# A change to a kernel

A Trainium2 kernel in Tile. Each change is traced through the code before it is run; then its result is given, and at the end why.

## The inputs

From the reference program:

~~~python
D_MODEL = 1024
BATCH = 1
SEQ = 512
DEPTH = 2
GRID_W = 64
CTX_LEN = 256
EXPAND = 2
D_INNER = EXPAND * D_MODEL
HG_HEAD_DIM = 128
HG_HEADS = D_INNER // HG_HEAD_DIM
HG_STREAMS = 5
FT_GROUPS = 8
FT_GROUP_DIM = D_INNER // FT_GROUPS
CHUNK = 64
N_MIXERS = 2
N_HGRN = (DEPTH + 1) // 2
N_FOURIER = DEPTH // 2
EPS = 1e-6
kernel_name = "hgrn2_fnet_interleaved_prefix_dit"
_drawn_inputs = setup_inputs
def setup_inputs(seed: int = 0) -> dict:
    key = jax.random.key(seed)
    ks = jax.random.split(key, 14)
    D, E = D_MODEL, D_INNER
    nrm = jax.random.normal
    return {
        'x': nrm(ks[0], (BATCH, SEQ, D), jnp.float32),
        'c': nrm(ks[1], (BATCH, D), jnp.float32),
        'ctx': nrm(ks[2], (BATCH, CTX_LEN, D), jnp.float32),
        'c_ctx': nrm(ks[3], (D,), jnp.float32),
        'ada_w': nrm(ks[4], (DEPTH, D, 3 * D), jnp.float32) * (0.5 * D ** -0.5),
        'ada_b': nrm(ks[5], (DEPTH, 3 * D), jnp.float32) * 0.01,
        'norm_g': 1.0 + 0.05 * nrm(ks[6], (DEPTH, D), jnp.float32),
        'hg_w_in': nrm(ks[7], (N_HGRN, D, HG_STREAMS * E), jnp.float32) * D ** -0.5,
        'hg_lb_logits': 0.5 * nrm(ks[8], (N_HGRN + 1, 2, E), jnp.float32),
        'hg_norm_g': 1.0 + 0.05 * nrm(ks[9], (N_HGRN, HG_HEAD_DIM), jnp.float32),
        'hg_w_out': nrm(ks[10], (N_HGRN, E, D), jnp.float32) * E ** -0.5,
        'ft_w_in': nrm(ks[11], (N_FOURIER, D, 2 * E), jnp.float32) * D ** -0.5,
        'ft_w_out': nrm(ks[12], (N_FOURIER, E, D), jnp.float32) * E ** -0.5,
        'final_g': 1.0 + 0.05 * nrm(ks[13], (D,), jnp.float32),
    }
def setup_inputs(seed=0):
    import zlib
    import numpy as np
    out = dict(_drawn_inputs(seed))
    spreads = {}
    factors = {'ctx': 8.0,
     'c_ctx': 8.0,
     'ada_b': 5.662,
     'norm_g': 3.503,
     'hg_lb_logits': 7.273,
     'hg_norm_g': 5.146}
    for name, (base, spread) in spreads.items():
        noise = np.random.default_rng([zlib.crc32(name.encode()), seed]).standard_normal(out[name].shape)
        drawn = base * np.exp(spread * noise) if base else spread * noise
        out[name] = __import__('jax').numpy.asarray(drawn.astype(out[name].dtype))
    for name, factor in factors.items():
        out[name] = (out[name] * factor).astype(out[name].dtype)
    return out
~~~

## The kernel

This version passes the check below. Parts that the changes do not touch are left out, as marked.

~~~python
from contextlib import ExitStack
import concourse.bass as bass
import concourse.tile as tile
from concourse import mybir
from concourse._compat import with_exitstack
F32 = mybir.dt.float32
F32R = mybir.dt.float32r
U8 = mybir.dt.uint8
AF = mybir.ActivationFunctionType
ALU = mybir.AluOpType
PSUM = bass.MemoryType.PSUM
P = 128
D = 1024
KT = D // P
T = 512
NT = T // P
TC = 256
NTC = TC // P
NH = 16
NG = 8
NF = 258
EPS = 1e-6
def view(t, off, dims):
    return bass.AP(t.tensor, t.offset + off, [t.ap[0]] + dims)
@with_exitstack
def hgrn_fourier_kernel(ctx: ExitStack, tc: tile.TileContext, a):
    nc = tc.nc
    v, s, g, pe = nc.vector, nc.scalar, nc.gpsimd, nc.tensor
    pc = ctx.enter_context(tc.tile_pool(name="pc", bufs=1))
    pw = ctx.enter_context(tc.tile_pool(name="pw", bufs=3))
    py = ctx.enter_context(tc.tile_pool(name="py", bufs=1))
    pd = ctx.enter_context(tc.tile_pool(name="pd", bufs=1, space=bass.MemoryType.DRAM))
    st_h = ExitStack()
    ph = st_h.enter_context(tc.tile_pool(name="ph", bufs=1))
    pp = ctx.enter_context(tc.tile_pool(name="pp", bufs=1, space=PSUM))
    def psum(tag, bufs, name):
        return pp.tile([P, 512], F32, tag=tag, name=name, bufs=bufs)
    def psP(name):
        return psum("P", 4, name)
    def psG(name):
        return psum("G", 2, name)
    def psM(name):
        return psum("M", 2, name)
    def split(hi, lo, src):
        s.activation(hi, src, AF.Copy)
        v.tensor_tensor(out=lo, in0=src, in1=hi.bitcast(F32), op=ALU.subtract)
    class Weights:
        def __init__(self, specs):
            self.specs, self.raw, self.parts = specs, [], []
        def loaded(self, n):
            while len(self.raw) <= min(n, len(self.specs) - 1):
                src, shape, _ = self.specs[len(self.raw)]
                j = len(self.raw)
                if src is None:
                    self.raw.append(None)
                    continue
                raw = pw.tile(shape, F32, tag="wr", name=f"wr{j}")
                nc.sync.dma_start(out=raw, in_=src)
                self.raw.append(raw)
        def halves(self, n):
            while len(self.parts) <= min(n, len(self.specs) - 1):
# ... lines 62 to 64 left out
                if j in pieces:
                    both = pw.tile([P, 2, KT // 2, P], F32R, tag="wh" if pieces[j] % 2 else "wl", name=f"wp{j}")
                    hi, lo = both[:, 0], both[:, 1]
                elif j == 3:
                    hi, lo = (p0.tile(shape, F32R, tag=f"junk{b}", name=f"wz{b}") for b in range(2))
                else:
                    hi = pw.tile(shape, F32R, tag="wh", name=f"wh{j}")
                    lo = pw.tile(shape, F32R, tag="wl", name=f"wl{j}")
                src = self.raw[j]
                if fold is not None:
                    src = fold(self, j)
                split(hi, lo, src)
                self.parts.append((hi, lo))
        def get(self, n):
            if n in pieces and pieces[n] < 5:
                self.halves(min(n + 4, n + 6 - pieces[n]))
            else:
                self.halves(n + 2 if n + 2 in pieces else n + 1)
            self.loaded(n + 3)
            return self.parts[n]
    def mm3(out, lh, ll, rh, rl, first, last):
        pe.matmul(out, lh, rh, start=first, stop=False)
        pe.matmul(out, lh, rl, start=False, stop=False)
        pe.matmul(out, ll, rh, start=False, stop=last)
    st_start = ExitStack()
    p0 = st_start.enter_context(tc.tile_pool(name="p0", bufs=1))
    ident = pc.tile([P, P], F32, name="ident")
    nc.sync.dma_start(out=ident, in_=a["ident"])
    vrow = p0.tile([P, P], F32, name="vrow")
    nc.sync.dma_start(out=vrow[:65, :], in_=a["vecs"])
    lrow = p0.tile([32, 2, P], F32, name="lrow")
    nc.sync.dma_start(out=lrow, in_=a["lbl"].rearrange("l r c -> r l c"))
    xs = p0.tile([P, NT + NTC, D], F32, name="xs")
    wa = {}
    def ada_load(d):
        wa[d] = []
        for j in range(2):
            h = KT // 2
            if d < 4:
                w = ph.tile([P, h, 256], F32, tag=f"t{2 * d + j}", name=f"wa{d}_{j}")
            else:
                w = p0.tile([P, h, 256], F32, name=f"wa{d}_{j}")
            nc.sync.dma_start(out=w, in_=a["ada_a"][d][:, j * h:(j + 1) * h, :])
            wa[d].append(w)
# ... lines 109 to 111 left out
    masks = pc.tile([P, 4, P], U8, name="masks")
    near_m = pc.tile([P, 32], U8, name="near_m")
    own_m = pc.tile([P, 32], F32, name="own_m")
    ones = pc.tile([P, 256], F32, name="ones")
    v.memset(ones, 1.0)
    ones_r = p0.tile([P, P], F32R, name="ones_r")
    v.tensor_copy(ones_r, ones[:, :P])
    nhalf = pc.tile([P, 8], F32, name="nhalf")
    g.memset(nhalf, -0.5)
    def keep_warm(n, name):
        wp = psG(name)
        for j in range(n):
            pe.matmul(wp, ones_r, view(ones_r, 0, [[0, 4], [1, P]]), start=True, stop=True)
# ... lines 125 to 127 left out
    vcol = pc.tile([P, 65], F32, name="vcol")
    v.tensor_copy(vcol, vp[:, :65])
    bp1 = pc.tile([P, 32], F32, name="bp1")
    v.tensor_scalar(out=bp1, in0=vcol[:, 16:48], scalar1=1.0, scalar2=None, op0=ALU.add)
    ngc = vcol[:, 64:65]
    lmx = p0.tile([32, P], F32, name="lmx")
    v.tensor_tensor(out=lmx, in0=lrow[:, 0, :], in1=lrow[:, 1, :], op=ALU.max)
    le = p0.tile([32, 2, P], F32, name="le")
    v.tensor_tensor(out=le, in0=lrow, in1=lmx.unsqueeze(1).broadcast_to([32, 2, P]), op=ALU.subtract)
    s.activation(le, le, AF.Exp)
    sgc = pc.tile([P, 16], F32, name="sgc")
    s.activation(sgc, vcol[:, 0:16], AF.Sigmoid)
    sel = p0.tile([P, 2], F32, name="sel")
# ... lines 141 to 143 left out
    scol = pc.tile([P, 2, KT], F32, name="scol")
    v.tensor_tensor(out=scol.rearrange("p a k -> p (a k)"), in0=vcol[:, 0:16], in1=sgc, op=ALU.mult)
    spad = p0.tile([P, KT, 32], F32, name="spad")
    g.memset(spad, 0.0)
    v.tensor_copy(spad[:, :, 0:2], scol.rearrange("p a k -> p k a"))
    v.tensor_tensor(out=lmx, in0=le[:, 0, :], in1=le[:, 1, :], op=ALU.add)
    v.reciprocal(lmx, lmx)
    v.tensor_tensor(out=lmx, in0=le[:, 0, :], in1=lmx, op=ALU.mult)
    lbc = pc.tile([P, 32], F32, name="lbc")
    omlb = pc.tile([P, 32], F32, name="omlb")
    def lower_bounds():
        lp = psM("lp")
        pe.transpose(lp[:, :32], lmx, ident[:32, :32])
        v.tensor_copy(lbc, lp[:, :32])
        v.tensor_scalar(out=omlb, in0=lbc, scalar1=-1.0, scalar2=1.0, op0=ALU.mult, op1=ALU.add)
    def rstd_of(ss, n, width, pool, name):
        r = pool.tile([P, n], F32, tag=f"rs{width}", name=f"rstd_{name}", bufs=4)
        g.tensor_scalar(out=r, in0=ss, scalar1=1.0 / width, scalar2=EPS, op0=ALU.mult, op1=ALU.add)
        g.tensor_tensor(out=r, in0=r, in1=nhalf[:, :n], op=ALU.pow)
        return r
    N = T + TC
    hlh = ph.tile([P, KT, N], F32R, name="hlh")
    hll = ph.tile([P, KT, N], F32R, name="hll")
    tiled = [t.rearrange("p k (n e c) -> p k e n c", e=2, c=P) for t in (hlh, hll)]
    mix = [None] * 4
    hlat = ([hlh[:, k, :T] for k in range(KT)], [hll[:, k, :T] for k in range(KT)])
    hctx = ([hlh[:, k, T:] for k in range(KT)], [hll[:, k, T:] for k in range(KT)])
    acol = pc.tile([P, KT, 2], F32, name="acol")
    bcol = pc.tile([P, KT, 2], F32, name="bcol")
    ss = p0.tile([P, NT + NTC], F32, name="ss")
    junk = [None, None]
    def square(n):
        if n < 2 or n == NT:
            for b in range(2):
                junk[b] = (p0 if n < NT else ph).tile([P, D], F32, tag=f"junk{b}" if n < NT else f"t{b}", name=f"junk{n}_{b}")
        if n % 2:
            v.scalar_tensor_tensor(out=junk[1], in0=xs[:, n, :], scalar=1.0, in1=xs[:, n, :], op0=ALU.mult, op1=ALU.mult,
                                   accum_out=ss[:, n:n + 1])
        else:
            s.activation(junk[0], xs[:, n, :], AF.Square, accum_out=ss[:, n:n + 1])
    def normalize(n):
        rst = rstd_of(ss[:, n:n + 1], 1, D, p0, f"x{n}")
        v.tensor_scalar(out=xs[:, n, :], in0=xs[:, n, :], scalar1=rst, scalar2=None, op0=ALU.mult)
    mcol = {}
    def ada_mm(d):
        rp = psM(f"rp{d}")
        for k in range(KT):
            j = 32 * (k % 4)
            pe.matmul(rp[j:j + 32, :256], spad[:, k, :], wa[d][k // 4][:, k % 4, :], start=(k < 4), stop=(k >= 4))
        row = p0.tile([P, 256], F32, tag="row", name=f"row{d}", bufs=2)
        s.activation(row, rp[:, :256], AF.Copy)
        mcol[d] = row
    def ada_cols(d):
        mp = psM(f"mp{d}")
        for h in range(2):
            pe.matmul(mp[:, h * 2:h * 2 + 2], mcol[d][:, h * P:(h + 1) * P], sel, start=True, stop=True)
        v.tensor_scalar(out=acol[:, d, :], in0=mp[:, 2:4], scalar1=bp1[:, 8 + d:9 + d],
                        scalar2=vcol[:, 48 + d:49 + d], op0=ALU.add, op1=ALU.mult)
        v.tensor_scalar(out=bcol[:, d, :], in0=mp[:, 0:2], scalar1=vcol[:, 16 + d:17 + d], scalar2=None, op0=ALU.add)
    turned = {}
    def turn(d, e):
        n0, n1 = ((0, NT), (NT, NT + NTC))[e]
        tp = turned[d, e] = psG(f"tp{d}_{e}")
        for n in range(n0, n1):
            pe.transpose(tp[:, (n - n0) * P:(n - n0 + 1) * P], xs[:, n, d * P:(d + 1) * P], ident)
    def modulate(d, e):
        n0, n1, th, tl = ((0, NT, *hlat), (NT, NT + NTC, *hctx))[e]
        w = (n1 - n0) * P
        tp = turned[d, e]
        s.activation(th[d], tp[:, :w], AF.Identity, scale=acol[:, d, e:e + 1], bias=bcol[:, d, e:e + 1])
        h32 = xs[:, n0:n1, d * P:(d + 1) * P]
        t3 = tp[:, :w].rearrange("p (n c) -> p n c", c=P)
        if e == 0 and d % 2:
            s.activation(h32, t3, AF.Identity, scale=acol[:, d, e:e + 1], bias=bcol[:, d, e:e + 1])
        else:
            v.tensor_scalar(out=h32, in0=t3, scalar1=acol[:, d, e:e + 1], scalar2=bcol[:, d, e:e + 1],
                            op0=ALU.mult, op1=ALU.add)
        v.tensor_tensor(out=tl[d].rearrange("p (n c) -> p n c", c=P), in0=h32,
                        in1=th[d].bitcast(F32).rearrange("p (n c) -> p n c", c=P), op=ALU.subtract)
    specs = []
    at = {}
    pieces = {}
    def spec(key, src, shape, fold=None):
        at[key] = len(specs)
        specs.append((src, shape, fold))
    def fold_piece(w, j):
        p = pieces[j]
        w.loaded(j - p + 1)
        f1, f2 = w.raw[j - p], w.raw[j - p + 1]
        a11, a12, a21, a22 = f1[:, :4], f1[:, 4:], f2[:, :4], f2[:, 4:]
        if p == 2:
            g.tensor_tensor(out=a21, in0=a21, in1=a22, op=ALU.add)
            g.tensor_tensor(out=a11, in0=a21, in1=a11, op=ALU.subtract)
        elif p == 4:
            g.tensor_tensor(out=a21, in0=a22, in1=a11, op=ALU.subtract)
        elif p == 5:
            g.tensor_tensor(out=a12, in0=a12, in1=a11, op=ALU.subtract)
        return (a11, a12, a11, a21, a21, a12, a22)[p]
    def head_specs(i):
        if i < 2:
            for st in (1, 2):
                spec(("w", i, st), a["hg_w"][i, st], [P, KT, P])
        else:
            for p in range(7):
                pieces[len(specs)] = p
                spec(("f", i, p), a["hg_w"][i, 1 + p] if p < 2 else None, [P, KT, P], fold_piece)
        for st in (0, 3):
            spec(("w", i, st), a["hg_w"][i, st], [P, KT, P])
    for pr in range(NH // 2):
        head_specs(2 * pr)
        for b in range(2):
            spec(("v", pr, b), a["hg_v"][pr, b], [P, 4, 256])
        head_specs(2 * pr + 1)
    for k in range(16):
        spec(("o0", 0, k), a["hg_wout"][k], [P, D])
    for k in range(13):
        spec(("o0", 1, k), a["hg_wout"][k], [P, D])
    def fold_sum(w, j):
        w.loaded(j + 1)
        eo = ph.tile([P, KT, P], F32, tag="hc11", name=f"eo{j}")
        v.tensor_tensor(out=eo, in0=w.raw[j], in1=w.raw[j + 1], op=ALU.add)
        return eo
    def fold_diff(w, j):
        eo = ph.tile([P, KT, P], F32, tag="hc11", name=f"eo{j}")
        v.tensor_tensor(out=eo, in0=w.raw[j - 1], in1=w.raw[j], op=ALU.subtract)
        return eo
    EARLY = 3
    zl = [(gr, sl) for gr in range(NG) for sl in range(2)]
    for j in range(EARLY):
        spec(("z",) + zl[j], a["ft_w"][zl[j][0], 2 + zl[j][1]], [P, KT, P])
    for gr in range(NG):
        spec(("u", gr, 0), a["ft_w"][gr, 0], [P, KT, P], fold_sum)
        spec(("u", gr, 1), a["ft_w"][gr, 1], [P, KT, P], fold_diff)
        for j in range(max(EARLY, 2 * gr + 2), min(16, 2 * gr + 4)):
            spec(("z",) + zl[j], a["ft_w"][zl[j][0], 2 + zl[j][1]], [P, KT, P])
    def fold_gate(w, j):
        v.tensor_tensor(out=w.raw[j], in0=w.raw[j], in1=gates[1], op=ALU.mult)
        return w.raw[j]
    for k in range(16):
        spec(("o1", k), a["ft_wout"][k], [P, D], fold_gate)
    W = Weights(specs)
    FIRST = (1, 2, 0, 3)
    with tc.manual_schedule(engines={mybir.EngineType.PE, mybir.EngineType.Activation, mybir.EngineType.DVE}):
        first = {}
        def product(j, k):
            st = FIRST[j]
            if k == 0:
                first[st] = psP(f"first{st}")
            mm3(first[st], W.parts[j][0][:, k, :], W.parts[j][1][:, k, :], hlat[0][k], hlat[1][k], k == 0, k == KT - 1)
        W.loaded(0)
        ada_load(1)
        ada_load(2)
        W.loaded(1)
        ada_load(3)
        ada_load(4)
        W.loaded(2)
        for d in range(5, KT):
            ada_load(d)
        W.loaded(3)
        for n in range(NTC):
            nc.sync.dma_start(out=xs[:, NT + n, :], in_=a["ctx"][n * P:(n + 1) * P, :])
        mraw = p0.tile([P, 5, P], F32, name="mraw")
        nc.sync.dma_start(out=mraw, in_=a["masks"][:, :5, :])
        keep_warm(24, "warm1")
        for n in range(NT):
            square(n)
        for n in range(NT):
            normalize(n)
        ada_mm(0)
        keep_warm(3, "warm2")
        todo = {2: [(0, 0), (1, 0)], 3: [(0, 1), (1, 1), (2, 0), (2, 1)]}
        for d in range(KT):
# ... lines 316 to 333 left out
        for j in range(3):
            product(j, KT - 2)
        for n in range(NT, NT + NTC):
            normalize(n)
        for j in range(3):
            product(j, KT - 1)
        g.tensor_copy(masks, mraw[:, 1:])
        for t, src in ((own_m, ident), (near_m, mraw[:, 0, :])):
            msum = p0.tile([P, 32], F32, tag="msum", name=f"msum{t.name}", bufs=2) if t is near_m else own_m
            g.tensor_tensor(out=msum, in0=src[:, 0:32], in1=src[:, 32:64], op=ALU.add)
            for j in (64, 96):
                g.tensor_tensor(out=msum, in0=msum, in1=src[:, j:j + 32], op=ALU.add)
            if t is near_m:
                g.tensor_copy(near_m, msum)
        for d in range(2):
            turn(d, 1)
        for d in range(KT):
            modulate(d, 1)
            product(3, d)
            if d + 2 < KT:
                turn(d + 2, 1)
    st_start.close()
    grow = [pd.tile([1, D], F32, name=f"grow{j}") for j in range(2)]
    gates = [None, None]
    yd = [pd.tile([P, T], F32, name=f"yd{i}") for i in range(13)]
    a1 = pc.tile([P, KT], F32, name="a1")
    b1 = pc.tile([P, KT], F32, name="b1")
    st_hgrn = ExitStack()
    sp = st_hgrn.enter_context(tc.tile_pool(name="sp", bufs=1))
    def mixes():
        for t in range(4):
            mix[t] = [ph.tile([P, KT // 2, N // 2], F32R, tag=f"t{2 * t + b}", name=f"mix{t}_{b}") for b in range(2)]
        for k in range(KT // 2):
            whole = []
            for e, tag in enumerate(("ar", "acc")):
                t = sp.tile([P, D], F32, tag=tag, name=f"whole{k}_{e}")
                kk = 4 * e + k
                g.tensor_tensor(out=t[:, :N], in0=hlh[:, kk, :].bitcast(F32), in1=hll[:, kk, :].bitcast(F32), op=ALU.add)
                w = t[:, :N].rearrange("p (n e c) -> p e n c", e=2, c=P)
                whole += [w[:, 0], w[:, 1]]
            b11, b12, b21, b22 = whole
            yield
            g.tensor_tensor(out=b22, in0=b22, in1=b12, op=ALU.subtract)
            g.tensor_tensor(out=b12, in0=b12, in1=b11, op=ALU.subtract)
            g.tensor_tensor(out=b11, in0=b22, in1=b11, op=ALU.add)
            g.tensor_tensor(out=b21, in0=b21, in1=b11, op=ALU.subtract)
            yield
            for t, src in ((2, b22), (0, b12), (1, b11), (3, b21)):
                split(*(mix[t][b][:, k, :].rearrange("p (n c) -> p n c", c=P) for b in range(2)), src)
                if t in (0, 3):
                    yield
    def ada_rest():
        todo = [(j, k) for j in range(4) for k in range(KT)]
        raws = []
        def fetch():
            if len(raws) < len(todo):
                j, k = todo[len(raws)]
                raw = sp.tile([P, D], F32, tag="ar", name=f"ar{j}_{k}")
                nc.sync.dma_start(out=raw, in_=a["ada_r"][j, k])
                raws.append(raw)
        fetch()
        for j in (0, 1, 2, 3):
            acc = sp.tile([P, D], F32, tag="acc", name=f"acc{j}")
            if j in (0, 3):
                v.memset(acc, 0.0)
                nc.sync.dma_start(out=acc[0:1, :], in_=a["brow"][(0 if j == 0 else 1):(1 if j == 0 else 2), :])
            for k in range(KT):
                yield
                raw = raws[j * KT + k]
                if k == 0 and j in (1, 2):
                    s.activation(acc, raw, AF.Copy, scale=scol[:, 0, k:k + 1])
                else:
                    s.activation(raw, raw, AF.Copy, scale=scol[:, 0, k:k + 1])
                    g.tensor_tensor(out=acc, in0=raw, in1=acc, op=ALU.add)
                fetch()
            yield
            if j in (0, 3):
                for h in range(2):
                    q = psM(f"gtp{j}_{h}")
                    pe.matmul(q, ones[:, :P], acc[:, h * 512:(h + 1) * 512], start=True, stop=True)
                    s.activation(acc[0:1, h * 512:(h + 1) * 512], q[0:1, :], AF.Copy)
                nc.sync.dma_start(out=grow[0 if j == 0 else 1], in_=acc[0:1, :])
            else:
                q = psM(f"gtp{j}")
                for d in range(KT):
                    pe.matmul(q[:, d:d + 1], acc[:, d * P:(d + 1) * P], ones[:, 0:1], start=True, stop=True)
                if j == 1:
                    v.tensor_tensor(out=b1, in0=q[:, :KT], in1=vcol[:, 32:40], op=ALU.add)
                else:
                    v.tensor_tensor(out=a1, in0=q[:, :KT], in1=bp1[:, 24:32], op=ALU.add)
                    v.tensor_tensor(out=a1, in0=a1, in1=vcol[:, 56:64], op=ALU.mult)
    LAST = 13
    vt_of = {}
    ys = []
    rr = sp.tile([P, 2, TC], F32, name="rr")
    v.memset(rr, 1.0)
    def proj_v(pr):
        vt = sp.tile([P, NT + NTC, 256], F32, tag="vt", name=f"vt{pr}", bufs=2)
        vt_of[pr] = vt
        hl = [W.get(at["v", pr, b]) for b in range(2)]
        for m in range(0, NT + NTC, 2):
            ps_ = psP(f"vps{pr}_{m}")
            for i in range(2):
                n = m + i
                (th, tl), n0 = (hlat, n) if n < NT else (hctx, n - NT)
                for k in range(KT):
                    wh, wl = hl[k // 4]
                    lh, ll = th[k][:, n0 * P:(n0 + 1) * P], tl[k][:, n0 * P:(n0 + 1) * P]
                    mm3(ps_[:, i * 256:(i + 1) * 256], lh, ll, wh[:, k % 4, :], wl[:, k % 4, :], k == 0, k == KT - 1)
                if i == 0:
                    yield None
            s.activation(vt[:, m:m + 2, :].rearrange("p a b -> p (a b)"), ps_, AF.Copy)
            yield None
    def lat_proj(ps_, wh, wl, th, tl):
        for k in range(KT):
            mm3(ps_, wh[:, k, :], wl[:, k, :], th[:, k, :], tl[:, k, :], k == 0, k == KT - 1)
            if k == KT // 2 - 1:
                yield None
    def proj(i):
        ff = sp.tile([P, 2, N], F32, tag="ff", name=f"ff{i}", bufs=2)
        z4 = sp.tile([P, 4, T], F32, tag="z4", name=f"z4_{i}", bufs=2)
        def gate(st):
            col = (st - 1) * NH + i
            s.activation(ff[:, 2 - st, :], ff[:, 2 - st, :], AF.Identity, scale=omlb[:, col:col + 1], bias=lbc[:, col:col + 1])
            s.activation(z4[:, 1 + st, :], ff[:, 2 - st, :T], AF.Identity, scale=-1.0, bias=1.0)
        q = sp.tile([P, T], F32, tag="q", name=f"q{i}", bufs=2)
        zs = sp.tile([P, T], F32, tag="zs", name=f"zs{i}", bufs=2)
        def silu(pl, dst):
            s.activation(dst, pl, AF.Sigmoid)
            v.tensor_tensor(out=dst, in0=pl, in1=dst, op=ALU.mult)
            if dst is q:
                v.tensor_tensor(out=z4[:, 0:2, :], in0=ff[:, :, :T], in1=q.unsqueeze(1).broadcast_to([P, 2, T]), op=ALU.mult)
        if i == 0:
            for st in (1, 2):
                s.activation(ff[:, 2 - st, :T], first[st], AF.Sigmoid)
            for st in (1, 2):
                wh, wl = W.get(at["w", i, st])
                pcx = psG(f"pfc{st}")
                for k in range(KT):
                    mm3(pcx[:, :TC], wh[:, k, :], wl[:, k, :], hctx[0][k], hctx[1][k], k == 0, k == KT - 1)
                s.activation(ff[:, 2 - st, T:], pcx[:, :TC], AF.Sigmoid)
                gate(st)
            silu(first[0], q)
            silu(first[3], zs)
            W.get(at["w", i, 3])
            yield scan(i, ff, z4, q, zs)
            return
        if i == 1:
            for st in (1, 2):
                wh, wl = W.get(at["w", i, st])
                pl = psP(f"pf{i}_{st}")
                yield from lat_proj(pl, wh, wl, hlh[:, :, :T], hll[:, :, :T])
                s.activation(ff[:, 2 - st, :T], pl, AF.Sigmoid)
                yield None
                pcx = psP(f"pfc{i}_{st}")
                for k in range(KT):
                    mm3(pcx[:, :TC], wh[:, k, :], wl[:, k, :], hctx[0][k], hctx[1][k], k == 0, k == KT - 1)
                s.activation(ff[:, 2 - st, T:], pcx[:, :TC], AF.Sigmoid)
                gate(st)
                yield None
        else:
            yield from blocks(i, ff, gate)
        for st, dst in ((0, q), (3, zs)):
            wh, wl = W.get(at["w", i, st])
            pl = psP(f"pq{i}_{st}")
            yield from lat_proj(pl, wh, wl, hlh[:, :, :T], hll[:, :, :T])
            silu(pl, dst)
            if st == 0:
                yield None
            else:
                yield scan(i, ff, z4, q, zs)
    def blocks(i, ff, gate):
        base = at["f", i, 0]
        nh = N // 2
        def out(st, half):
            return ff[:, 2 - st].rearrange("p (n e c) -> p e n c", e=2, c=P)[:, half]
        def tri(t):
            return t[:, :nh].rearrange("p (n c) -> p n c", c=P)
        def prod(p, rhs):
            acc = psP(f"px{i}_{p}")
            hi, lo = W.get(base + p)
            for k in range(KT // 2):
                mm3(tri(acc), hi[:, k, :], lo[:, k, :], rhs(0, k), rhs(1, k), k == 0, k == KT // 2 - 1)
            return acc
        def block(kh, half):
            return lambda b, k: tiled[b][:, kh * 4 + k, half]
        def mixed(t):
            return lambda b, k: mix[t][b][:, k, :].rearrange("p (n c) -> p n c", c=P)
        def kept(acc, name):
            c = sp.tile([P, nh], F32, tag="cc", name=f"{name}{i}", bufs=2)
            s.activation(c, acc[:, :nh], AF.Copy)
            return c
        def add(eng, dst, x, y):
            eng.tensor_tensor(out=dst, in0=x, in1=y, op=ALU.add)
        u = kept(prod(0, block(0, 0)), "u")
        yield None
        add(v, out(1, 0), tri(prod(1, block(1, 0))), tri(u))
        yield None
        add(v, u, prod(2, mixed(1))[:, :nh], u)
        yield None
        c5 = kept(prod(3, mixed(0)), "c5")
        add(g, out(1, 1), tri(u), tri(c5))
        yield None
        add(v, u, prod(4, mixed(2))[:, :nh], u)
        add(g, out(2, 1), tri(u), tri(c5))
        yield None
        add(v, out(1, 1), tri(prod(5, block(1, 1))), out(1, 1))
        s.activation(ff[:, 1, :], ff[:, 1, :], AF.Sigmoid)
        gate(1)
        yield None
        add(v, out(2, 0), tri(prod(6, mixed(3))), tri(u))
        s.activation(ff[:, 0, :], ff[:, 0, :], AF.Sigmoid)
        gate(2)
        yield None
    def scan(i, ff, z4, q, zs):
        vc = (i % 2) * P
        st = sp.tile([P, 2, NT, P], F32, tag="st", name=f"st{i}")
        kct = sp.tile([P, 4, P], F32, tag="os", name=f"kct{i}")
        def ctx_decay():
            v.tensor_tensor_scan(out=rr[:, 1, TC - 2::-1], data0=ff[:, 1, N - 1:T:-1], data1=ones[:, :TC - 1],
                                 initial=1.0, op0=ALU.mult, op1=ALU.mult)
            v.tensor_tensor_scan(out=rr[:, 0, 1:TC], data0=ff[:, 0, T:N - 1], data1=ones[:, :TC - 1],
                                 initial=1.0, op0=ALU.mult, op1=ALU.mult)
            s.activation(ff[:, :, T:], ff[:, :, T:], AF.Identity, scale=-1.0, bias=1.0)
            v.tensor_tensor(out=ff[:, :, T:], in0=ff[:, :, T:], in1=rr, op=ALU.mult)
        def ctx_turn():
            tp = psM(f"ctp{i}")
            for e in range(2):
                for n in range(NTC):
                    b = e * 2 + n
                    pe.transpose(tp[:, b * P:(b + 1) * P], ff[:, 1 - e, T + n * P:T + (n + 1) * P], ident)
            s.activation(kct.rearrange("p a b -> p (a b)"), tp, AF.Copy)
        def ctx_state():
            vt = vt_of[i // 2]
            sps = psM(f"s0_{i}")
            for e in range(2):
                for n in range(NTC):
                    pe.matmul(sps[:, e * P:(e + 1) * P], kct[:, e * 2 + n, :], vt[:, NT + n, vc:vc + P],
                              start=(n == 0), stop=(n == NTC - 1))
            s.activation(st[:, 0, 0, :], sps[:, :P], AF.Copy)
            s.activation(st[:, 1, NT - 1, :], sps[:, P:2 * P], AF.Copy)
        extra = {1: ctx_decay, 3: ctx_turn, 6: ctx_state}
        am = sp.tile([P, NT, P], F32, tag="am", name=f"am{i}")
        def side(h):
            kk = sp.tile([P, T], F32, tag="kk", name=f"kk{i}_{h}", bufs=2)
            s.activation(view(kk, 0, [[2 * h, T // (2 * h)], [h, 2], [1, h]]),
                         view(z4, 2 * T, [[2 * h, T // (2 * h)], [T + h, 2], [1, h]]), AF.Copy)
            return kk
        def sums(srcs):
            gp = psM(f"cs{i}")
            for e, src in enumerate(srcs):
                for j in range(4):
                    pe.matmul(gp[32 * j:32 * j + 32, e * P:(e + 1) * P], ones[:, :32],
                              view(src, 32 * j, [[P, NT], [1, 32]]), start=True, stop=True)
            return [view(gp, e * P, [[32, NT], [1, 32]]) for e in range(2)]
        def level_mask(lev):
            return masks[:, lev - 1, :].unsqueeze(1).broadcast_to([P, NT, P])
        ks = sp.tile([P, T], F32, tag="kk", name=f"ks{i}", bufs=2)
        v.tensor_tensor(out=ks, in0=z4[:, 2, :], in1=z4[:, 3, :], op=ALU.add)
        v.tensor_tensor(out=ks, in0=ks, in1=q, op=ALU.mult)
        pn = sp.tile([P, T], F32, tag="kk", name=f"pn{i}", bufs=2)
# ... lines 595 to 598 left out
        for lev in range(7):
# ... lines 600 to 615 left out
            if lev == 0:
                own, near = sums((ks, pn))
                amc = sp.tile([P, NT, 32], F32, tag="amc", name=f"amc{i}")
                v.tensor_tensor(out=amc, in0=own, in1=own_m.unsqueeze(1).broadcast_to([P, NT, 32]), op=ALU.mult)
                v.copy_predicated(amc, near_m.unsqueeze(1).broadcast_to([P, NT, 32]), near)
                for j in range(4):
                    c = slice(32 * j, 32 * j + 32)
                    s.activation(am[c, :, c], amc[c], AF.Copy)
            if lev < 6:
                kk = side(2 * h)
            if lev > 0:
                g3 = gp.rearrange("p (n t) -> p n t", n=NT)
                if lev >= 5:
                    for j in range(0, P, h):
                        c = slice(j, j + h)
                        o = slice(j ^ h, (j ^ h) + h)
                        s.activation(am[c, :, o], g3[c, :, o], AF.Copy)
                else:
                    v.copy_predicated(am, level_mask(lev), g3)
            tn = sp.tile([P, 2, nb // 2], F32, tag=f"tt{lev}", name=f"tt{i}_{lev}")
# ... lines 636 to 643 left out
        kt = [sp.tile([P, 3, P], F32, tag="kk", name=f"kt{i}_{e}", bufs=2) for e in range(2)]
        for e in range(2):
            tp = psM(f"ktp{i}_{e}")
            for n in range(3):
                c0 = (n + e) * P
                pe.transpose(tp[:, n * P:(n + 1) * P], z4[:, 2 + e, c0:c0 + P], ident)
            s.activation(kt[e].rearrange("p a b -> p (a b)"), tp[:, :3 * P], AF.Copy)
        yield
        for e in range(2):
# ... lines 653 to 666 left out
        os_ = sp.tile([P, NT, P], F32, tag="os", name=f"os{i}")
        oss = sp.tile([P, NT], F32, tag="oss", name=f"oss{i}", bufs=2)
# ... lines 669 to 672 left out
        for n in range(NT):
            s.activation(os_[:, n, :], op[:, n * P:(n + 1) * P], AF.Copy, scale=r[:, n:n + 1])
        yield
        tp = psM(f"otp{i}")
        for n in range(NT):
            pe.transpose(tp[:, n * P:(n + 1) * P], os_[:, n, :], ident)
        y = py.tile([P, T], F32, tag="y" if i < LAST else f"y{i}", name=f"y{i}")
# ... lines 680 to 683 left out
    acc0 = {}
    def acc_of(m, hf):
        if (m, hf) not in acc0:
            acc0[m, hf] = (psP, psP, psG, psM)[m](f"o0a{m}_{hf}")
        return acc0[m, hf]
    back = [(k, 0) for k in range(LAST)], [(k, 1) for k in range(LAST)]
    got = {}
    def y_fetch(k, r, ahead):
        n = back[r].index((k, r))
        for kk, _ in back[r][:n + 1 + ahead]:
            if (kk, r) not in got:
                t = got[kk, r] = (fp if r else sp).tile([P, 256], F32, tag="yr" if r else "cc", name=f"yr{r}_{kk}",
                                                        bufs=3 if r else 2)
                nc.sync.dma_start(out=t, in_=yd[kk][:, r * 256:(r + 1) * 256])
        return got[k, r]
    def y_parts(k, r, late=True):
        y2 = (fp if late else sp).tile([P, 2, 256], F32R, tag="o0y" if late else "q", name=f"o0y{r}_{k}", bufs=2)
        src = ys[k][:, r * 256:(r + 1) * 256] if k >= LAST else y_fetch(k, r, 2 if late else 1)
        split(y2[:, 0], y2[:, 1], src)
        return y2
    def out0_step(k, y2, w, m, hf, first, last):
        c, cm = slice(hf * 512, hf * 512 + 512), slice((m % 2) * P, (m % 2) * P + P)
        mm3(acc_of(m, hf), y2[:, 0, cm], y2[:, 1, cm], w[0][:, c], w[1][:, c], first, last)
    def out0_early():
        for k in range(LAST):
            w = W.get(at["o0", 0, k])
            y2 = y_parts(k, 0, False)
            for m in range(2):
                for hf in range(2):
                    out0_step(k, y2, w, m, hf, k == 0, False)
            yield
    def out0_late():
        for k in range(LAST, 16):
            w = W.get(at["o0", 0, k])
            for r in range(2):
                y2 = y_parts(k, r)
                for m in (2 * r, 2 * r + 1):
                    for hf in range(2):
                        out0_step(k, y2, w, m, hf, r == 1 and k == LAST, r == 0 and k == 15)
            yield
        held = []
        for k in range(LAST):
            held.append((k, y_parts(k, 1), W.get(at["o0", 1, k])))
            if k == LAST - 2:
                continue
            for m, hfs in ((2, (0, 1)), (3, (0,)), (3, (1,))) if k == LAST - 1 else ((2, (0, 1)), (3, (0, 1))):
                for kk, y2, w in held:
                    for hf in hfs:
                        out0_step(kk, y2, w, m, hf, False, kk == LAST - 1)
            held = []
            yield
    def projections():
        for pr in range(NH // 2):
            yield from proj(2 * pr)
            yield from proj_v(pr)
            yield from proj(2 * pr + 1)
    scans = []
    side_work = ada_rest()
    mix_work = mixes()
    step = 0
    def advance():
        while scans:
            try:
                next(scans[0])
                return
            except StopIteration:
                scans.pop(0)
    for made in projections():
        advance()
        if made is not None:
            scans.append(made)
        step += 1
        next(mix_work, None)
        if step > 30 and step % 3 == 0:
            next(side_work, None)
    filler = out0_early()
    for k in range(LAST):
        advance()
        next(filler)
    while scans:
        advance()
    for _ in side_work:
        pass
    st_hgrn.close()
    st_h.close()
    fp = ctx.enter_context(tc.tile_pool(name="fp", bufs=1))
    ph = ctx.enter_context(tc.tile_pool(name="ph1", bufs=1))
    x1 = fp.tile([P, NT, D], F32, name="x1")
    ss1 = fp.tile([P, 2 * NT], F32, name="ss1")
    xn = [[fp.tile([P, D], F32R, tag=f"xn{n}_{b}", name=f"xn{n}_{b}") for b in range(2)] for n in range(NT)]
    h1h = ph.tile([P, KT, T], F32R, tag="hlh", name="h1h")
    h1l = ph.tile([P, KT, T], F32R, tag="hll", name="h1l")
    tabs, dg = [], [None] * NT
    def table(n):
        traw = pw.tile([P, 2, NF], F32, tag="wr", name=f"traw{n}")
        nc.sync.dma_start(out=traw, in_=a["tab"][:, n])
        tab = fp.tile([P, 2, 2, NF], F32R, tag=f"tb{n}", name=f"tab{n}")
        split(tab[:, :, 0, :], tab[:, :, 1, :], traw)
        tabs.append(tab)
    for n in range(NT):
        nc.sync.dma_start(out=x1[:, n, :], in_=a["x"][n * P:(n + 1) * P, :])
    for j in range(2):
        gates[j] = fp.tile([P, D], F32, tag=f"gate{j}", name=f"gate{j}")
        nc.sync.dma_start(out=gates[j], in_=grow[j].broadcast_to([P, D]))
    def residual(n, acc):
        for hf in range(2):
            c = slice(hf * 512, hf * 512 + 512)
            t = fp.tile([P, 512], F32, tag="jk", name=f"res{n}_{hf}", bufs=2)
            v.tensor_tensor(out=t, in0=acc[hf], in1=gates[0][:, c], op=ALU.mult)
            v.tensor_tensor(out=x1[:, n, c], in0=x1[:, n, c], in1=t, op=ALU.add)
    def sum_sq(dst, col, src, name):
        for hf in range(2):
            c = slice(hf * 512, hf * 512 + 512)
            jk = fp.tile([P, 512], F32, tag="jk", name=f"{name}{hf}", bufs=2)
            s.activation(jk, src[:, c], AF.Square, accum_out=dst[:, 2 * col + hf:2 * col + hf + 1])
        tot = fp.tile([P, 1], F32, tag="tot", name=f"{name}t", bufs=2)
        v.tensor_tensor(out=tot, in0=dst[:, 2 * col:2 * col + 1], in1=dst[:, 2 * col + 1:2 * col + 2], op=ALU.add)
        return rstd_of(tot, 1, D, fp, name)
    def tail0(n, acc):
        residual(n, acc)
        r = sum_sq(ss1, n, x1[:, n, :], f"x1_{n}")
        dg[n] = fp.tile([P, P], F32, tag="dg", name=f"dg{n}", bufs=2)
        v.tensor_scalar(out=dg[n], in0=ident, scalar1=r, scalar2=None, op0=ALU.mult)
        s.activation(xn[n][0], x1[:, n, :], AF.Copy, scale=r)
        v.scalar_tensor_tensor(out=xn[n][1], in0=x1[:, n, :], scalar=r, in1=xn[n][0].bitcast(F32),
                               op0=ALU.mult, op1=ALU.subtract)
    def turn1(d, r):
        tp = (psP if r == 0 else psM)(f"h1t{d}_{r}")
        for m in range(2):
            pe.matmul(tp[:, m * P:(m + 1) * P], x1[:, 2 * r + m, d * P:(d + 1) * P], dg[2 * r + m], start=True, stop=True)
        c = slice(r * 256, (r + 1) * 256)
        s.activation(h1h[:, d, c], tp[:, :256], AF.Identity, scale=a1[:, d:d + 1], bias=b1[:, d:d + 1])
        h32 = fp.tile([P, 256], F32, tag="jk", name=f"h132_{d}_{r}", bufs=2)
        if r == 0:
            s.activation(h32, tp[:, :256], AF.Identity, scale=a1[:, d:d + 1], bias=b1[:, d:d + 1])
        else:
            v.tensor_scalar(out=h32, in0=tp[:, :256], scalar1=a1[:, d:d + 1], scalar2=b1[:, d:d + 1],
                            op0=ALU.mult, op1=ALU.add)
        v.tensor_tensor(out=h1l[:, d, c], in0=h32, in1=h1h[:, d, c].bitcast(F32), op=ALU.subtract)
    dft = ph.tile([P, 2, 4, P], F32R, tag="hc10", name="dft")
    def channel_table():
        draw = pw.tile([P, 4, P], F32, tag="wr", name="draw")
        nc.sync.dma_start(out=draw, in_=a["dft"])
        split(dft[:, 0], dft[:, 1], draw)
    def acc_row(m):
        return [acc0[m, hf] for hf in range(2)]
# ... lines 830 to 841 left out
    def z_act(key, zp):
        j = (2 * key[0] + key[1]) % 4
        zz = (ph if j == 3 else fp).tile([P, T], F32, tag="hc00" if j == 3 else f"zz{j}", name=f"zz{key[0]}_{key[1]}")
        s.activation(zz, zp, AF.Sigmoid)
        v.tensor_tensor(out=zz, in0=zp, in1=zz, op=ALU.mult)
        zs_of[key] = zz
    def z_full(key):
        wh, wl = W.get(at[("z",) + key])
        zp = psP(f"zp{key[0]}_{key[1]}")
        for k in range(KT):
            mm3(zp, wh[:, k, :], wl[:, k, :], h1h[:, k, :], h1l[:, k, :], k == 0, k == KT - 1)
        z_act(key, zp)
    def z_half(zp, wp, r):
        c = slice(r * 256, (r + 1) * 256)
        for k in range(KT):
            mm3(zp[:, c], wp[0][:, k, :], wp[1][:, k, :], h1h[:, k, c], h1l[:, k, c], k == 0, k == KT - 1)
# ... lines 858 to 867 left out
    for d in range(KT):
        for e in range(2):
# ... lines 870 to 873 left out
            if e == 0:
                htp = ph.tile([P, 2, 2, NF], F32R, tag=f"ht{d}", name=f"ht{d}")
            ht = htp[:, e]
            s.activation(ht[:, 0, :], hp[:, :NF], AF.Copy, scale=a1[:, d:d + 1])
            v.scalar_tensor_tensor(out=ht[:, 1, :], in0=hp[:, :NF], scalar=a1[:, d:d + 1], in1=ht[:, 0, :].bitcast(F32),
                                   op0=ALU.mult, op1=ALU.subtract)
            if e == 0:
                h0 = fp.tile([P, 2], F32, tag="h0", name=f"h0_{d}", bufs=2)
# ... lines 882 to 884 left out
                v.tensor_copy(ht[:, 0, 0:1], h0[:, 1:2])
                v.tensor_tensor(out=ht[:, 1, 0:1], in0=h0[:, 1:2], in1=ht[:, 0, 0:1].bitcast(F32), op=ALU.subtract)
            hx[e][d] = ht
    wm = pw.tile([P, KT, NG], F32, tag="wr", name="wm")
    nc.sync.dma_start(out=wm, in_=a["ft_mid"])
    wmh = ph.tile([P, KT, P], F32R, tag="hc00", name="wmh")
    wml = ph.tile([P, KT, P], F32R, tag="hc01", name="wml")
# ... lines 892 to 897 left out
    mid8 = fp.tile([NG, NF], F32, tag="jk", name="mid8", bufs=2)
    v.tensor_copy(mid8, mp[:NG, :NF])
    mid = []
    for b in range(2):
        m = fp.tile([1, NG // 2, NF], F32, tag=f"tb{b}", name=f"mid{b}")
# ... lines 903 to 905 left out
    for gr in range(NG):
        u2 = fp.tile([P, 2, 2, NF], F32R, tag=f"tb{2 + gr % 2}", name=f"u{gr}")
# ... lines 908 to 924 left out
        y2 = fp.tile([P, 2, T], F32, tag=f"xn{gr // 2}_{gr % 2}", name=f"yf{gr}")
# ... lines 926 to 931 left out
    fg = fp.tile([P, D], F32, tag="gate0", name="fg")
    nc.sync.dma_start(out=fg, in_=a["fg"].broadcast_to([P, D]))
    ss2 = fp.tile([P, 2 * NT], F32, name="ss2")
# ... lines 935 to 937 left out
    def finish(m):
        for hf in range(2):
            c = slice(hf * 512, hf * 512 + 512)
            v.scalar_tensor_tensor(out=x1[:, m, c], in0=x1[:, m, c], scalar=rs[m], in1=fg[:, c],
                                   op0=ALU.mult, op1=ALU.mult)
            nc.sync.dma_start(out=a["out"][m * P:(m + 1) * P, c], in_=x1[:, m, c])
    for k in range(16):
        wh, wl = W.get(at["o1", k])
        y2 = fp.tile([P, 2, T], F32R, tag=f"tb{k % 4}", name=f"o1y{k}")
# ... lines 947 to 950 left out
        for m, hfs in [(m, (0, 1)) for m in range(3)] + ([(3, (0, 1))] if k < 15 else [(3, (0,)), (3, (1,))]):
            for hf in hfs:
                for (kk, wh, wl, y2) in held:
                    c, cm = slice(hf * 512, hf * 512 + 512), slice(m * P, (m + 1) * P)
                    mm3(banks[m][hf], y2[:, 0, cm], y2[:, 1, cm], wh[:, c], wl[:, c], kk == 0, kk == 15)
            if k == 15 and hfs[-1] == 1:
                for hf in range(2):
                    c = slice(hf * 512, hf * 512 + 512)
# ... lines 959 to 1018 left out
def kernel(**inputs):
    import concourse.bacc as bacc
    from concourse.bass_utils import run_bass_kernel_spmd
    nc = bacc.Bacc("TRN2", target_bir_lowering=False, num_devices=1, dynamic_dma_scratch_size=1024)
    arrays = _layouts(**inputs)
    aps = {k: nc.dram_tensor(k, t.shape, mybir.dt.from_np(t.dtype), kind="ExternalInput").ap() for k, t in arrays.items()}
    aps["out"] = nc.dram_tensor("out", (T, D), F32, kind="ExternalOutput").ap()
    with tile.TileContext(nc) as tc:
        hgrn_fourier_kernel(tc, aps)
    got = run_bass_kernel_spmd(nc, [arrays], core_ids=[0])
    return got.results[0]["out"].reshape(1, T, D)
~~~

## The check

Each version is built for the chip and then run in the instruction-level simulator with its race detector on. The run must end, and the outputs must be finite and agree with the reference within bounds. A version can fail by a data race, a semaphore race, a deadlock, NaN or inf, wrong values, a read of memory that it has not written, or a refusal by the build. The simulator fills memory that was never written with NaN and refuses most reads of bytes that still belong to an earlier tile. Tile gives a tile its slot at its first write; tiles of one tag take their slots in the order in which the code first writes them, while other ready work may be reordered; a deadlock over slots is found when the kernel is built. The race detector takes semaphore waits and drains, with what follows from them, as order. Queue order serves between TensorE's matmuls and transposes, except in the row-tile case below; on another engine it does not order a compute instruction's write after an earlier compute instruction's read, whatever the distance. It also counts as data races, when nothing orders them, two engines on one PSUM bank and 32-partition quadrant, reads included; two matmuls from different row tiles of one tiling mode into one bank and quadrant; and two Pool instructions in which different Q7 cores both read or both write the same 16 partitions, the cores being counted from each operand's start partition. A wait on an engine's compute instruction covers its earlier compute instructions. Most reads of SBUF or PSUM bytes last written under another tensor's name are refused, padding included.

## Change 1, to the kernel above

~~~diff
--- before.py
+++ after.py
@@ -223,6 +223,7 @@
     specs = []
     at = {}
     pieces = {}
+    PLAIN = 4
     def spec(key, src, shape, fold=None):
         at[key] = len(specs)
         specs.append((src, shape, fold))
@@ -232,15 +233,15 @@
         f1, f2 = w.raw[j - p], w.raw[j - p + 1]
         a11, a12, a21, a22 = f1[:, :4], f1[:, 4:], f2[:, :4], f2[:, 4:]
         if p == 2:
-            g.tensor_tensor(out=a21, in0=a21, in1=a22, op=ALU.add)
-            g.tensor_tensor(out=a11, in0=a21, in1=a11, op=ALU.subtract)
+            v.tensor_tensor(out=a21, in0=a21, in1=a22, op=ALU.add)
+            v.tensor_tensor(out=a11, in0=a21, in1=a11, op=ALU.subtract)
         elif p == 4:
-            g.tensor_tensor(out=a21, in0=a22, in1=a11, op=ALU.subtract)
+            v.tensor_tensor(out=a21, in0=a22, in1=a11, op=ALU.subtract)
         elif p == 5:
-            g.tensor_tensor(out=a12, in0=a12, in1=a11, op=ALU.subtract)
+            v.tensor_tensor(out=a12, in0=a12, in1=a11, op=ALU.subtract)
         return (a11, a12, a11, a21, a21, a12, a22)[p]
     def head_specs(i):
-        if i < 2:
+        if i < PLAIN:
             for st in (1, 2):
                 spec(("w", i, st), a["hg_w"][i, st], [P, KT, P])
         else:
@@ -403,8 +404,8 @@
                 if k == 0 and j in (1, 2):
                     s.activation(acc, raw, AF.Copy, scale=scol[:, 0, k:k + 1])
                 else:
-                    s.activation(raw, raw, AF.Copy, scale=scol[:, 0, k:k + 1])
-                    g.tensor_tensor(out=acc, in0=raw, in1=acc, op=ALU.add)
+                    v.scalar_tensor_tensor(out=acc, in0=raw, scalar=scol[:, 0, k:k + 1], in1=acc,
+                                           op0=ALU.mult, op1=ALU.add)
                 fetch()
             yield
             if j in (0, 3):
@@ -478,7 +479,7 @@
             W.get(at["w", i, 3])
             yield scan(i, ff, z4, q, zs)
             return
-        if i == 1:
+        if i < PLAIN:
             for st in (1, 2):
                 wh, wl = W.get(at["w", i, st])
                 pl = psP(f"pf{i}_{st}")
@@ -753,8 +754,9 @@
         if made is not None:
             scans.append(made)
         step += 1
-        next(mix_work, None)
-        if step > 30 and step % 3 == 0:
+        if step % 2 == 0:
+            next(mix_work, None)
+        if step > 40 and step % 3 == 0:
             next(side_work, None)
     filler = out0_early()
     for k in range(LAST):
~~~

### Trace

1. The diff in order.
   - `PLAIN = 4` is a new Python constant beside `pieces`.
   - `fold_piece` moves four in-place `tensor_tensor` calls on "wr" tiles from `g` to `v`.
   - `head_specs` and `proj` now treat heads 2 and 3 as plain, which changes spec indices, "wr", "wh" and "wl" traffic, and psP tiles.
   - `ada_rest` replaces a ScalarE scaling plus a Pool add by one `v.scalar_tensor_tensor` on "ar" and "acc".
   - The driver loop calls `mix_work` on even steps and `side_work` from step 42.

2. Names. `PLAIN` is bound before `spec` and before the loop that calls `head_specs`. `proj` is a closure in the same function, so both tests see 4. Spec building and consumption therefore agree: heads 0 to 3 ask for `at["w", i, 1]` and `at["w", i, 2]`, and `blocks` asks for `at["f", i, 0]` only from head 4.

3. Does `a["hg_w"][i, st]` for heads 2 and 3 hold ordinary weights? `_layouts` is left out, but the fold tells what it needs. With f1 = (A11, A12) and f2 = (A21, A22), p2 makes S1 = A21+A22 and S2 = S1−A11. Piece 4 makes A22−S2 = A11−A21, and piece 5 makes A12−S2. `out(1, 0)` is A11 times block(0,0) plus A12 times block(1,0), which is the plain product of `hg_w[i, 1]` over all eight k for the first column half. `out(2, 0)` is the second row of the same product. So slots 1 and 2 are plain stream matrices with the k halves in order, and the direct product gives the same values. Both source shapes are `[P, KT, P]`.

4. Spec indices by hand. Head 0 has 0–3, v has 4–5, head 1 has 6–9, head 2 has 10–13, v has 14–15, head 3 has 16–19, and head 4 starts with pieces 20–26. The special case `j == 3` still names head 0's stream 3. The tag of a piece goes by `pieces[j] % 2`, not by the index, so the shift leaves it alone.

5. Weight slots. In the new plain stretch, `get(9)` finds 11 not in `pieces`, so it runs `halves(10)` and `loaded(12)`. Raws 10, 11 and 12 share three "wr" slots, and raw 10 is already split. In `proj_v(1)`, `get(14)` and `get(15)` hold parts 14, 15 and 16: three "wh" and three "wl" slots. The entry to the pieces moves from 9→10 to 19→20. `get(18)` runs `halves(20)`, `get(19)` runs `halves(21)`, and `get(20)` runs `halves(24)`. The last "wl" tiles are then 20, 22 and 24, where 24 takes over from 19, whose matmuls are already written. "wh" has 19, 21, 23, and 19 is finished as well. No slot asks for a later reader.

6. Fold on `v`. Could a rewrite of a11 overtake a read by piece 0's split? That read is an `s.activation` and a `v` subtract on the same raw tile. Tile tracks access history per tile and gives the waits, for ScalarE and VectorE alike. `out=a21, in0=a21` is exact aliasing of an elementwise op, all operands start at partition 0 in SBUF, and `tensor_tensor` has no 2-port mode by the Trainium skill's VectorE page, so no split in halves disturbs it. The old Pool form also computed fp32.

7. `ada_rest`. The new instruction gives raw·scol + acc, which is what the two old ones gave. `scol[:, 0, k:k + 1]` is a `[P, 1]` fp32 pointer scalar in "pc", written in the start section. For j = 0 and 3, `acc` has the memset and the `brow` DMA before k = 0; for j = 1 and 2 the kept `activation` writes it at k = 0. The following `fetch()` asks for the single "ar" slot; its DMA must wait for the release, which now depends on the `v` reader. Two SBUF inputs both start in quadrant 0, so the hang condition for VectorE does not arise.

8. Steps per head. `proj(0)` yields 1, `proj_v` yields 6. A plain head yields 3+3 for the two gates, then 2+2, thus 10. A `blocks` head yields 7+4 = 11. Pair 0 ends at step 17, head 2 at 27, v at 33, head 3 at 43. Six later pairs of 28 end at 211.

9. Is `mix` complete when read? `mixes` yields four times per k, so 16 calls finish every split, the last falling in call 16. On even steps that is step 32. The first reader is `mixed(1)` in head 4's piece 2, written while item 46 is produced. Pieces 0 and 1 read only `tiled`. The gap is 13 steps, so every mix slice is written under its own name before it is read.

10. "ar" and "acc" belong to both generators. The last `whole` tile is read by call 16 at step 32. The first call of `ada_rest` is at step 42, the first multiple of 3 above 40. Thus no `whole` tile of a later k stands behind an "ar" tile, and the order of first writes is the order of release. `ada_rest` has 36 yields and needs 37 calls: 42 + 108 = 150, below 211. The `for _ in side_work` drain stays as a backstop before `grow`, `a1` and `b1` are used.

11. Do the shorter heads crowd the scans? `ff`, `z4`, `q` and `zs` have two slots, so the safe order is that scan i has its reads written before head i+2 writes. Scan 0 joins at step 1, and head 2's first `ff` write is in item 19: 17 calls. Its `z4` write is now in item 20 rather than 23, after 18 calls. Scan 1 joins at 17; head 3 writes `ff` in item 35 and `z4` in item 36, again 17 and 18 calls. Scan 2 joins at 27; head 4 writes `ff` in item 45.

12. The yield count of `scan` is partly left out. The passing version gave 28 steps per pair, an average of 14 calls per scan. If a scan takes 14, scan 1 runs over 18–31 and scan 2 over 32–45. Scan 2's `ff` reads in `ctx_decay` and `ctx_turn` come early, and head 4's `z4` is not written until item 49. The drift of two steps is absorbed. Head 14's scan joins at 194, 17 steps before the end, the same distance as before (196 of 213), so `out0_early` meets the "q" slots and `yd` much as it did.

13. PSUM. Heads 2 and 3 take `pl` and `pcx` from tag "P", four slots, each tile evacuated by a sigmoid before the next pair needs it. One tile fills a whole bank, so no two live tiles share one. The `:TC` matmuls start with `k == 0`. `gate` reads all N columns of `ff`, after both the `:T` and the `T:` writes. No tag or shape grew, so no space sum is due.

14. Weighing. No fault was met. The riskiest access is the delayed `mix` read in `blocks`, closed by `if step % 2 == 0` finishing at step 32 ahead of item 46; next is the slot order of "ar" and "acc", closed by `step > 40`. The remaining doubt is the unseen length of `scan`. The forecast is that the version should pass.

Verdict before the run: it passes the check (chance of passing: 88 in 100).

### Result

The version passed the check. It also gave the right result on a Trainium2 chip.

## Why change 1 passed

A near version read memory that it had not written, or went out of bounds:

~~~text
RuntimeError: Attempt to read data for sbuf tensor mix1_0_829 (id: 111) accessed memory that's uninitialized
~~~

From that version to this one:

~~~diff
--- before.py
+++ after.py
@@ -755,7 +755,7 @@
             scans.append(made)
         step += 1
-        if step % 3 == 0:
+        if step % 2 == 0:
             next(mix_work, None)
-        if step > 54 and step % 3 == 0:
+        if step > 40 and step % 3 == 0:
             next(side_work, None)
     filler = out0_early()
~~~

Head 4 is now the first head to use `blocks`, and its piece 2 reads `mix[1]` through `mixed(1)`. Those bytes come from `mixes`, a generator that the driver loop advances. It needs four calls per k, and the order `((2, b22), (0, b12), (1, b11), (3, b21))` with a yield after t 0 and t 3 puts the k = 3 splits of `mix[1]` and `mix[3]` in call 16.

The items count out as 1 for head 0, 6 for `proj_v`, 10 for head 1, 10 for head 2, 6 and 10. Head 4 therefore begins at item 44, and piece 2 is written in item 46, when the calls of steps 1 to 45 have been made. With `if step % 2 == 0` call 16 falls at step 32.

In the near version `if step % 3 == 0` gives 15 calls by step 45; call 16 would come at step 48. The k = 3 part of `mix[1]` is thus read before the code writes it. The message names `mix1_0_829` as uninitialized, which is that tile's high half.

The rule comes from the code and the message: Tile orders accesses that the program has written, and cannot wait for a write that the program issues later. Before the change, call 16 fell at step 16 and the first reader in item 20.

The trace in hindsight. The forecast was right, and step 9 decided it: 16 calls, step 32, first reader in item 46; all recount correctly. Step 10's 42 + 108 = 150 and step 8's 211 hold too.

One slip, harmless: step 1 has "four in-place `tensor_tensor` calls". Three write one of their own inputs; the p == 4 call writes a21 from a22 and a11.

Step 12 rested on a guess, "an average of 14 calls per scan", since `scan` is partly left out. The pass settles that its slots cause no deadlock or stale read, not that the number is 14. Step 3 inferred the layout of `hg_w` without `_layouts`; the right values on the chip settle it.

To carry over. When a change alters how often a side generator is advanced, or which loop item first reads its product, count the calls made before that item against the call that writes the last slice.
